# A change to a kernel

A Trainium2 kernel in raw Bass. Each change is traced through the code before it is run; then its result is given, and at the end why.

## The inputs

From the reference program:

~~~python
D_MODEL = 1024
BATCH = 1
SEQ = 256
DEPTH = 1
EPS = 1e-5
ROPE_THETA = 10000.0
GLA_HEADS = 4
GLA_DK = 64
GLA_DV = 128
GLA_GATE_RANK = 16
GLA_GATE_TEMP = 16.0
GLA_CHUNK = 64
GLA_QK = GLA_HEADS * GLA_DK
GLA_V = GLA_HEADS * GLA_DV
DIL_PAIRS = ((128, 1), (512, 4), (2048, 16))
DIL_GROUPS = 3
DIL_HEADS = 4
DIL_HEAD_DIM = 128
DIL_BLOCK = 128
DIL_W = DIL_GROUPS * DIL_HEADS * DIL_HEAD_DIM
DIL_OUT = DIL_HEADS * DIL_HEAD_DIM
N_BRANCHES = 2
MEM_LEN = 256
XATTN_HEADS = 4
XATTN_HEAD_DIM = 128
N_EXPERTS = 32
TOP_K = 4
D_FF = D_MODEL
SWIGLU_ALPHA = 1.702
SWIGLU_LIMIT = 7.0
MOE_BLOCK = 256
IN_SIZES = (GLA_QK, GLA_QK, GLA_V, GLA_V, GLA_GATE_RANK, DIL_W, DIL_W, DIL_W)
D_IN = 2 * GLA_QK + 2 * GLA_V + GLA_GATE_RANK + 3 * DIL_W
kernel_name = "hybrid_gla_dilated_moe_block"
~~~

The reference program's inputs, by name, type and shape:

~~~text
x: float32 [1, 256, 1024]
mem: float32 [1, 256, 1024]
positions: int32 [1, 256]
norm1_g: float32 [1, 1024]
w_in: float32 [1, 1024, 6160]
w_gla_a2: float32 [1, 16, 256]
b_gla_a2: float32 [1, 256]
gla_norm_g: float32 [1, 512]
w_branch_gla: float32 [1, 512, 1024]
w_branch_dil: float32 [1, 512, 1024]
w_branch_gate: float32 [1, 1024, 2048]
b_branch_gate: float32 [1, 2048]
w_mix_out: float32 [1, 1024, 1024]
norm2_g: float32 [1, 1024]
mem_norm_g: float32 [1, 1024]
w_xq: float32 [1, 1024, 512]
w_xkv: float32 [1, 1024, 1024]
w_xo: float32 [1, 512, 1024]
norm3_g: float32 [1, 1024]
w_router: float32 [1, 1024, 32]
b_router: float32 [1, 32]
w_gate: float32 [1, 32, 1024, 1024]
b_gate: float32 [1, 32, 1024]
w_up: float32 [1, 32, 1024, 1024]
b_up: float32 [1, 32, 1024]
w_down: float32 [1, 32, 1024, 1024]
b_down: float32 [1, 32, 1024]
final_norm_g: float32 [1024]
~~~

## The kernel

This version passes the check below. Parts that the changes do not touch are left out, as marked.

~~~python
from collections import namedtuple
from contextlib import ExitStack
import numpy as np
import concourse.bass as bass
from concourse import mybir
F32 = mybir.dt.float32
F16 = mybir.dt.float16
I32 = mybir.dt.int32
U32 = mybir.dt.uint32
ALU = mybir.AluOpType
ACT = mybir.ActivationFunctionType
AX = mybir.AxisListType.X
P = 128
T = 256
TT = T // P
D = 1024
C = D // P
# ... lines 18 to 20 left out
GH = 4
DH = 128
NG = 3
NH = 4
SUB = 32
NSUB = P // SUB
# ... lines 27 to 36 left out
ATT_SCALE = DH ** -0.5
TWO_PI_HI = 6.28125
TWO_PI_LO = 2 * np.pi - TWO_PI_HI
MAGIC = 12582912.0
UNIT = 2048
NSLOT = 8
WIDE = 2 * UNIT
EARLY = 3
BANKS = 8
HALVES = ["q_g", "k_g", "v_g0", "v_g1", "r_g0", "r_g1"]
HALVES += [f"{k}{g}{a}" for k in ("q_d", "k_d", "v_d") for g in range(NG) for a in range(2)]
HALVES += [f"eg{q}" for q in range(8)] + ["xk0", "gla0", "dil0", "gla1", "dil1", "xk1"]
HALVES += [f"mix{q}" for q in range(4)] + ["xv0", "xv1", "xq0", "xq1", "xo0", "xo1"]
HALF = UNIT
WS = 64.0
# ... lines 52 to 69 stand in the diff
FILLS += ["xv10", "xq0", "xv11", "xq1", "xs0", "xs1", "xs2", "xs3", "xt0", "xt1", "xt2", "xpv0", "xt3", "xpv1"]
FILLS += [f"xo{n}{t}" for n in range(2) for t in range(TT)]
FILLS += [f"f_T{i}" for i in range(4)] + ["rt", "rl", "pos", "all"]
assert len(set(FILLS)) == len(FILLS)
LAST_FILL = {k: k for k in HALVES if k in FILLS}
LAST_FILL.update({"gla0": "bg1", "dil0": "bd1", "gla1": "bg3", "dil1": "bd3", "xv1": "xv11",
                  "xo0": "xo01", "xo1": "xo11"})
_N = FILLS.index("f_T0")
BANK = {f: i % BANKS if i < _N else (i - _N) % 4 for i, f in enumerate(FILLS)}
TURN = {f: sum(BANK[e] == BANK[f] for e in FILLS[:i]) for i, f in enumerate(FILLS)}
USES = [sum(BANK[f] == b for f in FILLS) for b in range(BANKS)]
ExpertSems = namedtuple("ExpertSems", [
# ... lines 82 to 84 left out
def _program(nc, A, out):
    ctx = ExitStack()
    with ctx:
        def sb(name, shape, dt=F32):
            return ctx.enter_context(nc.sbuf_tensor(name, shape, dt))
        def sem(name):
            return ctx.enter_context(nc.semaphore(name))
        ring = sb("ring", [P, NSLOT * WIDE])
# ... lines 93 to 99 left out
        ident = sb("ident", [P, P])
# ... lines 101 to 104 left out
        vT = sb("vT", [P, 44])
# ... lines 106 to 113 left out
        st = sb("st", [P, 64])
# ... lines 115 to 128 left out
        qr = region(ring, at, NG * 2, 2, T)
        kr = region(ring, at + 3072, NG * 2, 2, T)
        vd = region(ring, at + 6144, TT, NG * NH * DH)
        brows = region(ring, at + 6144, 2, D)
        kS = region(ring, at + 9216, 2, TT, NSUB, P)
        S = region(ring, at + 11264, 2, 9 * P)
# ... lines 135 to 138 left out
        og = region(ring, at + 17408, TT, GH * P)
# ... lines 140 to 149 left out
        def rotary_cut(u, part, i):
            src = raw[u % EARLY].rearrange("p (c i n) -> p c i n", c=2 * C, i=2)
            dst = cut[u % EARLY].rearrange("p k (i c n) -> p k i c n", i=2, c=2 * C)
            return dst[:, part, i], src[:, :, i]
        aT = parts(reg_a, 0, C)
# ... lines 155 to 182 left out
        ogT = parts(reg_o, 0, 4)
        odT = parts(reg_o, 1024, 4)
# ... lines 185 to 190 left out
        qS = region(reg_l, 2048, 2, T)
        qX = region(reg_l, 2560, 2, P)
        kX = region(reg_l, 2816, 2, P)
# ... lines 194 to 210 left out
        pt = [ctx.enter_context(nc.psum_tensor(f"bank{b}", [P, 512], F32)) for b in range(BANKS)]
# ... lines 212 to 214 left out
        half_ld = [sem(f"half_ld{s}") for s in range(EARLY)]
# ... lines 216 to 221 left out
        dve_chain, act_chain, pool_chain = sem("dve_chain"), sem("act_chain"), sem("pool_chain")
# ... lines 223 to 227 left out
        s_ready, s_exp, s_prob, merged_sum, merged_ready = (sem(n) for n in
            ("s_ready", "s_exp", "s_prob", "merged_sum", "merged_ready"))
# ... lines 230 to 236 left out
        def expert_sems(prefix):
# ... lines 238 to 241 left out
            return ExpertSems(late_ld=[sem(f"{prefix}late_ld{s}") for s in range(NSLOT)], **z)
# ... lines 243 to 246 left out
        def emptied(eng, name):
            eng.wait_ge(free[BANK[name]], TURN[name] + 1)
        def chain(eng, s):
            count = [0]
            def link(ins):
                count[0] += 1
                ins.then_inc(s, 1)
                eng.wait_ge(s, count[0])
# ... lines 255 to 318 left out
        def _(sp):
# ... lines 320 to 339 left out
            def dense_left(i):
                u = max(u for u in range(len(HALVES)) if u % EARLY == i % EARLY)
                if i < EARLY:
                    sp.wait_ge(w_low, u + 1)
                else:
                    take(sp, LAST_FILL[HALVES[u]])
            first = [0]
            def first_units(n):
                for v in range(first[0], first[0] + n):
                    i = (v + EARLY) % NSLOT
                    if v == 0:
                        take(sp, "pv1")
                    elif i < EARLY:
                        dense_left(2 * i)
                        dense_left(2 * i + 1)
                    load(v, v // UPE, first_round, True)
                first[0] += n
            for u, name in enumerate(HALVES):
                if u == 1:
                    sp.wait_ge(ld_rows, 16 * 5)
                if u >= EARLY:
# ... lines 361 to 367 stand in the diff
            load(SPARE, SPARE // UPE, first_round, True)
            first_units(NSLOT - first[0])
            for piece in range(4):
                if piece < 3:
                    sp.wait_ge(first_round.gu_used, piece + 1)
                else:
                    sp.wait_ge(first_round.h_full, 1)
                for v in FIRST_PIECES:
                    load(v, v // UPE, first_round, True, piece, 4)
            for v in range(SPARE + 3, per):
                before = v - NSLOT - 1
                unit_left(before if before < SPARE else before + 1, 0, first_round)
                load(v, v // UPE, first_round, True)
            def body(n, k, z, last=False):
                for v in range(per - UPE if last else per):
                    unit_left(v - NSLOT, k * EG, z)
                    load(v, n * EG + v // UPE, z)
                if last:
                    for pair in ((0, 1), (2, 3), (4,), (5,)):
                        units = [per - UPE + i for i in pair]
                        for v in units:
                            unit_left(v - NSLOT, k * EG, z)
# ... lines 390 to 394 left out
            with sp.If(more > 0):
                with sp.Fori(0, ROUNDS - 1) as r:
                    with sp.Fori(0, GROUPS) as n:
                        sp.wait_ge(more_rounds.group_done, r * GROUPS + n + 1)
                        for v in range(per):
                            if v >= NSLOT:
                                unit_left(v - NSLOT, (r * GROUPS + n) * EG, more_rounds)
# ... lines 402 to 414 left out
        def _(pool):
# ... lines 416 to 439 left out
            pool.memset(kS, 0.0).then_inc(consts, 1)
# ... lines 441 to 472 left out
        def _(act):
# ... lines 474 to 482 left out
            def free_bank(name):
                return free[BANK[name]]
            halves = [0]
            def cut_ahead(name, ahead=2):
                while halves[0] < min(HALVES.index(name) + ahead + 1, len(HALVES)):
                    u = halves[0]
                    halves[0] += 1
                    act.wait_ge(half_ld[u % EARLY], 16 * (u // EARLY + 1))
                    if u >= EARLY:
                        take(act, LAST_FILL[HALVES[u - EARLY]])
                    if HALVES[u][:3] in ("q_d", "k_d"):
                        for i in range(2):
                            dst, src = rotary_cut(u, 0, i)
                            ins = act.activation(dst, src, ACT.Copy, scale=WS)
                    else:
                        ins = act.activation(cut[u % EARLY][:, 0, :], raw[u % EARLY], ACT.Copy, scale=WS)
                    ins.then_inc(w_high, 1)
            def high(dst, src, scale):
                act.activation(dst, src, ACT.Copy, scale=scale).then_inc(x_high, 1)
            def high_T(prefix, q, dst, gain):
                b = take(act, f"{prefix}{q}")
                for i in range(2):
                    high(dst[:, 0, 2 * q + i, :], b[:, i * T:(i + 1) * T], gain[:, 2 * q + i:2 * q + i + 1])
            def squares(norm, src, junk, t, part, n):
                act.activation(junk[:, t, part * n:(part + 1) * n], src[:, t, part * n:(part + 1) * n], ACT.Square,
                               accum_out=ssq[:, norm, t, part:part + 1]).then_inc(norm_ss, 1)
# ... lines 509 to 521 left out
            for name, dst in (("q_g", qg), ("k_g", kg)):
# ... lines 523 to 526 left out
                unscaled(dst.rearrange("p a b -> p (a b)"), b[:]).then_inc(free_bank(name), 1)
            b = take(act, "alr")
            act.wait_ge(consts, 9)
            act.activation(alr[0:16, :], b[0:16, 0:T], ACT.Copy, scale=1 / WS).then_inc(free_bank("alr"), 1)
# ... lines 531 to 534 left out
            for a in range(2):
                cut_ahead(f"v_g{a}")
                b = take(act, f"v_g{a}")
                unscaled(vg[:, :, a * 256:(a + 1) * 256], two_tiles(b)).then_inc(free_bank(f"v_g{a}"), 1)
# ... lines 539 to 551 left out
            copy(B.rearrange("p a b -> p (a b)"), b[:]).then_inc(free_bank("cum"), 1)
            act.wait_ge(anchors, 1)
            for fc in range(2):
                for t in range(TT):
                    if not (fc and t):
                        cut_ahead(f"k_d{fc}{t}")
                    for i in range(NSUB):
                        a0 = t * P + i * SUB
# ... lines 560 to 564 left out
            act.activation(qX, B[:, :, P:T], ACT.Exp).then_inc(gla_exp, 1)
# ... lines 566 to 569 left out
            cut_ahead("k_d21")
            for g in range(NG):
                for a in range(2):
                    cut_ahead(f"v_d{g}{a}")
                    b = take(act, f"v_d{g}{a}")
                    o = g * 512 + a * 256
                    unscaled(vd[:, :, o:o + 256], two_tiles(b)).then_inc(free_bank(f"v_d{g}{a}"), 1)
                if g == 1:
                    for q in range(4):
                        high_T("m_T", q, memT, vT[:, 8:16])
            for t in range(TT):
                b = take(act, f"go{t}")
                for hd in range(GH):
                    act.activation(og[:, t, hd * P:(hd + 1) * P], b[:, hd * P:(hd + 1) * P], ACT.Square,
                                   accum_out=st[:, 8 + t * 4 + hd:9 + t * 4 + hd]).then_inc(go_ss, 1)
            def softmax_exp(hd):
                act.wait_ge(s_ready, hd + 1)
                for t, (c0, c1) in enumerate(((0, 3 * P), (3 * P, 9 * P))):
                    act.activation(S[:, hd % 2, c0:c1], S[:, hd % 2, c0:c1], ACT.Exp, scale=ATT_SCALE,
                                   bias=st[:, 36 + 2 * (hd % 2) + t:37 + 2 * (hd % 2) + t],
                                   accum_out=st[:, 40 + 2 * (hd % 2) + t:41 + 2 * (hd % 2) + t]).then_inc(s_exp, 1)
            def probs_T(hd):
                for g in range(2):
                    b = take(act, f"pt{hd}{g}")
                    copy(PT[:, hd % 2, g, :], b[:, 0:3 * P]).then_inc(free_bank(f"pt{hd}{g}"), 1)
            def branch_gates(q):
                cut_ahead(f"eg{q}")
                b = take(act, f"eg{q}")
                for i in range(2):
                    c = 2 * q + i
                    ins = act.activation(gates[:, c, :], b[:, i * T:(i + 1) * T], ACT.Tanh, scale=0.5 / WS,
                                         bias=vT[:, 28 + c:29 + c])
                ins.then_inc(free_bank(f"eg{q}"), 1)
# ... lines 603 to 627 stand in the diff
                act.wait_ge(merged_sum, q + 1)
                high(mergedT[:, 0, 2 * q:2 * q + 2, :].rearrange("p a b -> p (a b)"),
                     gates[:, 2 * q:2 * q + 2, :].rearrange("p a b -> p (a b)"), 0.5 / WS)
            x_keys(1)
            for q in range(4):
                cut_ahead(f"mix{q}")
                emptied(act, f"mix{q}")
                for t in range(TT):
                    squares(2, h, xn, t, q, 256)
            cut_ahead("xv0")
            b = take(act, "xv0")
            unscaled(xv[:, :, 0:256], two_tiles(b)).then_inc(free_bank("xv0"), 1)
            for q in range(4):
                high_T("c_T", q, aT, vT[:, 16:24])
            cut_ahead("xv1")
            def x_values(t):
                b = take(act, f"xv1{t}")
                unscaled(xv[:, t, 256:512], b[:, 0:256]).then_inc(free_bank(f"xv1{t}"), 1)
            def x_queries(a):
                b = take(act, f"xq{a}")
                unscaled(xq[:, 2 * a:2 * a + 2, :].rearrange("p a b -> p (a b)"), b[:])\
                    .then_inc(free_bank(f"xq{a}"), 1)
# ... lines 650 to 652 left out
            cut_ahead("xq1")
            x_queries(1)
            def x_exp(hd):
                act.wait_ge(xs_max, hd + 1)
                b = pt[BANK[f"xs{hd}"]]
                for t in range(TT):
                    act.activation(xP[:, hd, t, :], b[:, t * M:(t + 1) * M], ACT.Exp, scale=ATT_SCALE,
                                   bias=st[:, 44 + 2 * (hd % 2) + t:45 + 2 * (hd % 2) + t],
                                   accum_out=st[:, 48 + 2 * (hd % 2) + t:49 + 2 * (hd % 2) + t])\
                        .then_inc(xs_exp if t == 0 else free_bank(f"xs{hd}"), 1)
            def x_probs_T(hd):
                b = take(act, f"xt{hd}")
                copy(xPT[:, hd].rearrange("p a b -> p (a b)"), b[:]).then_inc(free_bank(f"xt{hd}"), 1)
# ... lines 666 to 679 left out
            def routed_T(q):
# ... lines 681 to 684 left out
                ins.then_inc(free_bank(f"f_T{q}"), 1)
# ... lines 686 to 697 left out
            for t in range(TT):
                act.activation(g4[:, t, :], top[:, t, 0:TOPK], ACT.Exp, bias=st[:, 52 + t:53 + t],
                               accum_out=st[:, 54 + t:55 + t]).then_inc(top_exp, 1)
            b = take(act, "all")
            act.activation(totals, b[:, 0:E], ACT.Relu, scale=0.5 / SLOTS, bias=neg_half[:, 0:1],
                           accum_out=st[:, 60:61]).then_inc(free_bank("all"), 1)
            def body(n, k, z, first, last):
# ... lines 705 to 711 left out
                for j in range(EG):
                    if first and j == 1:
                        act.wait_ge(gT_full, 1)
                        copy(gateT[0:E, :], pt[3][0:E, 0:T]).then_inc(gT_done, 1)
                    act.wait_ge(z.h_full, k * 2 * EG + (2 * j + 1))
                    copy(hs[:, 0:4].rearrange("p c q -> p (c q)"), pt[0][:]).then_inc(z.hs_act, 1)
                    if j == 0:
                        act.wait_ge(z.selT_full, 2 * k + 1)
                        copy(selT[:, 0:2].rearrange("p e t s -> p (e t s)"), pt[2][:]).then_inc(z.selT_act, 1)
# ... lines 721 to 725 left out
                    copy(y, pt[2][:]).then_inc(z.y_ready, 1)
            expert_groups(act, body)
            for t in range(TT):
                for i in range(2):
# ... lines 730 to 732 left out
                    act.activation(xn[:, t, i * 512:(i + 1) * 512], pt[4 + 2 * t + i][:], ACT.Square,
                                   accum_out=st[:, 56 + 2 * t + i:57 + 2 * t + i]).then_inc(fin_ss, 1)
        LINKS = 3 * 2 * EG
        @block.vector
        def _(dve):
            link = chain(dve, dve_chain)
            roots = [0]
            def rsqrt_mean(dst, src, n):
                dve.tensor_scalar(dst, src, 1.0 / n, EPS, ALU.mult, ALU.add).then_inc(root_asked, 1)
                roots[0] += 1
                dve.wait_ge(root_done, roots[0])
            def free_bank(name):
                return free[BANK[name]]
            squared, halves, highs = [0], [0], [0]
            def cut_ahead(name, ahead=2):
                while halves[0] < min(HALVES.index(name) + ahead + 1, len(HALVES)):
                    u = halves[0]
                    halves[0] += 1
                    dve.wait_ge(w_high, u + 1)
                    if HALVES[u][:3] in ("q_d", "k_d"):
                        for i in range(2):
                            dst, src = rotary_cut(u, 1, i)
                            ins = dve.scalar_tensor_tensor(dst, src, WS, rotary_cut(u, 0, i)[0],
                                                           ALU.mult, ALU.subtract)
                    else:
                        ins = dve.scalar_tensor_tensor(cut[u % EARLY][:, 1, :], raw[u % EARLY], WS,
                                                       cut[u % EARLY][:, 0, :], ALU.mult, ALU.subtract)
                    ins.then_inc(w_low, 1)
# ... lines 761 to 764 left out
            def low_T(prefix, q, dst, gain):
                b = take(dve, f"{prefix}{q}")
                highs[0] += 1
                for i in range(2):
                    c = 2 * q + i
                    highs[0] -= i
                    ins = low(dst[:, 1, c, :], b[:, i * T:(i + 1) * T], gain[:, c:c + 1], dst[:, 0, c, :])
                ins.then_inc(free_bank(f"{prefix}{q}"), 1)
# ... lines 773 to 789 left out
            dve.tensor_scalar(vT[:, 28:44], b[:, 28:44], 0.5, None, ALU.mult).then_inc(free_bank("vec"), 1)
# ... lines 791 to 826 left out
            for a in range(2):
# ... lines 828 to 831 left out
                dve.scalar_tensor_tensor(v, v, 1.0, b[:].rearrange("p (t n) -> p t n", t=TT), ALU.add, ALU.mult)\
                    .then_inc(free_bank(f"r_g{a}"), 1)
            b = take(dve, "lg")
            dve.wait_ge(ln_ready, 1)
            dve.scalar_tensor_tensor(la.rearrange("p a b -> p (a b)"), b[:], 0.0,
                                     lnz.rearrange("p a b -> p (a b)"), ALU.min, ALU.subtract)\
                .then_inc(free_bank("lg"), 1)
            def rotary(name, dst, before):
# ... lines 840 to 846 left out
                dve.tensor_tensor(dst[:, 0, :], rot[:, 0, 0, :], rot[:, 1, 1, :], ALU.subtract)
                dve.tensor_tensor(dst[:, 1, :], rot[:, 0, 1, :], rot[:, 1, 0, :], ALU.add)\
                    .then_inc(free_bank(name), 1)
# ... lines 850 to 852 left out
            for g in range(NG):
                for a in range(2):
                    rotary(f"q_d{g}{a}", qr[:, 2 * g + a], before)
                    before = f"q_d{g}{a}"
            b = take(dve, "bias")
            dve.tensor_copy(bT[:].rearrange("p a c e -> p (a c e)"), b[:]).then_inc(free_bank("bias"), 1)
            emptied(dve, "cum")
            dve.tensor_scalar(st[:, 16:32].rearrange("p (f i) -> p f i", f=2),
                              B[:, :, SUB // 2::SUB], -1.0, None, ALU.mult).then_inc(anchors, 1)
            def rotary_keys(g, before):
                for a in range(2):
                    rotary(f"k_d{g}{a}", kr[:, 2 * g + a], before)
# ... lines 865 to 869 left out
            emptied(dve, "q_g")
            emptied(dve, "k_g")
            dve.scalar_tensor_tensor(qS, qS, 16 * GLA_SCALE, qg, ALU.mult, ALU.mult)
            dve.scalar_tensor_tensor(qX, qX, GLA_SCALE, qg[:, :, P:T], ALU.mult, ALU.mult)
            dve.tensor_tensor(kX, kX, kg[:, :, 0:P], ALU.mult)
            for t in range(TT):
                for i in range(NSUB):
                    n = (i + 1) * SUB
                    ins = dve.tensor_tensor(kS[:, :, t, i, 0:n], kS[:, :, t, i, 0:n], kg[:, :, t * P:t * P + n],
                                            ALU.mult)
            ins.then_inc(gla_qk, 1)
# ... lines 881 to 887 stand in the diff
                dve.tensor_copy(scT[:, hd, 2 * P:3 * P], b[:, 2 * P:3 * P]).then_inc(free_bank(f"gs{hd}"), 1)
            for q in range(4):
                low_T("m_T", q, memT, vT[:, 8:16])
            for a in range(2):
                cut_ahead(f"v_d2{a}")
            for t in range(TT):
                dve.wait_ge(go_ss, 4 * t + 4)
                rsqrt_mean(st[:, 8 + 4 * t:12 + 4 * t], st[:, 8 + 4 * t:12 + 4 * t], P)
                b = pt[BANK[f"go{t}"]]
                for hd in range(GH):
                    sl = slice(hd * P, (hd + 1) * P)
                    ins = dve.scalar_tensor_tensor(og[:, t, sl], b[:, sl], st[:, 8 + 4 * t + hd:9 + 4 * t + hd],
                                                   sr[:, t, sl], ALU.mult, ALU.mult)
                ins.then_inc(free_bank(f"go{t}"), 1)
# ... lines 902 to 924 stand in the diff
                dve.wait_ge(s_exp, 2 * hd + 2)
                link(dve.reciprocal(st[:, 40 + 2 * i:42 + 2 * i], st[:, 40 + 2 * i:42 + 2 * i]))
                dve.tensor_scalar(S[:, i, 0:3 * P], S[:, i, 0:3 * P], st[:, 40 + 2 * i:41 + 2 * i], None, ALU.mult)
                dve.tensor_scalar(S[:, i, 3 * P:9 * P], S[:, i, 3 * P:9 * P], st[:, 41 + 2 * i:42 + 2 * i], None,
                                  ALU.mult).then_inc(s_prob, 1)
            def probs_T(hd):
                b = take(dve, f"pt{hd}2")
                dve.tensor_copy(PT[:, hd % 2, 2, :], b[:, 0:3 * P]).then_inc(free_bank(f"pt{hd}2"), 1)
            def out_low(name, dst, a):
# ... lines 934 to 954 stand in the diff
                    b = take(dve, f"bg{q}")
                    if q == 0:
                        emptied(dve, "eg7")
                    g0 = gates[:, 2 * q:2 * q + 2, :].rearrange("p a b -> p (a b)")
                    dve.scalar_tensor_tensor(g0, g0, 1.0, b[:], ALU.add, ALU.mult).then_inc(free_bank(f"bg{q}"), 1)
                cut_ahead(f"dil{i}")
                for q in (2 * i, 2 * i + 1):
                    b = take(dve, f"bd{q}")
                    g0 = gates[:, 2 * q:2 * q + 2, :].rearrange("p a b -> p (a b)")
                    g1 = gates[:, 8 + 2 * q:10 + 2 * q, :].rearrange("p a b -> p (a b)")
                    dve.scalar_tensor_tensor(g1, g1, 1.0, b[:], ALU.add, ALU.mult).then_inc(free_bank(f"bd{q}"), 1)
                    emptied(dve, f"bd{q}")
                    dve.tensor_tensor(g0, g0, g1, ALU.add).then_inc(merged_sum, 1)
                    m = mergedT[:, :, 2 * q:2 * q + 2, :].rearrange("p k a b -> p k (a b)")
                    low(m[:, 1], g0, 0.5 / WS, m[:, 0]).then_inc(merged_ready, 1)
            cut_ahead("xk1")
            for q in range(4):
                cut_ahead(f"mix{q}")
                b = take(dve, f"mix{q}")
                hh = h[:, :, q * 256:(q + 1) * 256]
                dve.scalar_tensor_tensor(hh, b[:].rearrange("p (t n) -> p t n", t=TT), 1 / WS, hh, ALU.mult, ALU.add)\
                    .then_inc(free_bank(f"mix{q}"), 1)
            normed(2, 4, lambda t: h[:, t, :], lambda t: xn[:, t, :], 4)
            cut_ahead("xv0")
            for q in range(4):
                low_T("c_T", q, aT, vT[:, 16:24])
            cut_ahead("xv1")
            def x_max(hd):
# ... lines 983 to 986 left out
                dve.tensor_scalar(st[:, 44 + 2 * i:46 + 2 * i], m, -ATT_SCALE, None, ALU.mult)\
# ... lines 988 to 1006 left out
            for n in range(2):
                cut_ahead(f"xo{n}")
                for t in range(TT):
                    b = take(dve, f"xo{n}{t}")
                    hh = h[:, t, n * 512:(n + 1) * 512]
                    dve.scalar_tensor_tensor(hh, b[:], 1 / WS, hh, ALU.mult, ALU.add)\
                        .then_inc(free_bank(f"xo{n}{t}"), 1)
            dve.wait_ge(ld_route, 48)
            def routed_T(q):
                b = take(dve, f"f_T{q}")
                dve.tensor_tensor(fT[:, 2 * q:2 * q + 2, :], b[:].rearrange("p (a b) -> p a b", a=2),
                                  bc(g3[:, 2 * q:2 * q + 2], T), ALU.mult).then_inc(free_bank(f"f_T{q}"), 1)
# ... lines 1019 to 1029 left out
            dve.tensor_scalar(st[:, 6:8], st[:, 6:8], 1.0 / D, EPS, ALU.mult, ALU.add).then_inc(root_asked, 1)
# ... lines 1031 to 1033 left out
            dve.tensor_copy(rtp, b[:, 0:T]).then_inc(free_bank("rt"), 1)
# ... lines 1035 to 1039 left out
            ins.then_inc(free_bank("rl"), 1)
# ... lines 1041 to 1058 left out
            dve.memset(st[:, 61:62], 0.0).then_inc(free_bank("pos"), 1)
# ... lines 1060 to 1067 left out
            def body(n, k, z, first, last):
# ... lines 1069 to 1093 left out
                for j in range(EG):
                    e = n * EG + j
                    def hidden():
                        dve.wait_ge(z.h_full, k * 2 * EG + (2 * j + 2))
                        dve.tensor_copy(hs[:, 4:8].rearrange("p c q -> p (c q)"), pt[1][:]).then_inc(z.hs_dve, 1)
# ... lines 1099 to 1105 left out
                    for i in range(2):
# ... lines 1107 to 1117 left out
                        dve.scalar_tensor_tensor(l_sb[:, cc, :], l_sb[:, cc, :], 1.0, g_sb[:, cc, :],
                                                 ALU.add, ALU.mult).then_inc(z.lin_chain, 1)
# ... lines 1120 to 1124 left out
            def before_round(r):
                dve.wait_ge(round_chain, r + 1)
                dve.tensor_scalar(place, place, -float(SLOTS), None, ALU.add).then_inc(round_chain, 1)
                dve.wait_ge(round_chain, r + 2)
                dve.memset(st[:, 62:63], 0.0)
            def after_rounds():
                dve.tensor_scalar(place, place, float(SLOTS * (ROUNDS - 1)), None, ALU.add).then_inc(round_chain, 1)
# ... lines 1132 to 1136 left out
            def asked(t):
# ... lines 1138 to 1140 left out
                dve.tensor_scalar(v, v, 1.0 / D, EPS, ALU.mult, ALU.add).then_inc(root_asked, 1)
# ... lines 1142 to 1158 left out
        def _(pe):
            mm = pe.matmul
            def fill(name):
                if TURN[name]:
                    pe.wait_ge(free[BANK[name]], TURN[name])
                return pt[BANK[name]]
            def filled(ins, name):
                ins.then_inc(full[BANK[name]], 1)
            def weights(name):
                u = HALVES.index(name)
                pe.wait_ge(w_low, u + 1)
                return cut[u % EARLY].rearrange("p k (c n) -> p k c n", n=SRC[name].shape[2])
            PASSES = ((0, 0), (0, 1), (1, 0))
            def feature_major(name, w, rhs, nk, col=0, chunk_ready=None):
                b = fill(name)
                for i in range(2):
                    o = col + i * P
                    for c in range(nk):
                        if chunk_ready and i == 0:
                            chunk_ready(c)
                        for k, (pw, px) in enumerate(PASSES):
                            ins = mm(b[:, i * T:(i + 1) * T], w[:, pw, c, o:o + P], rhs[:, px, c, :],
                                     start=(c == 0 and k == 0), stop=(c == nk - 1 and k == 2))
                filled(ins, name)
# ... lines 1183 to 1229 left out
            for t in range(TT):
                ins = mm(b[:, t * T:(t + 1) * T], alr[0:17, t * P:(t + 1) * P], w2[0:17, :], start=True, stop=True)
            filled(ins, "lg")
            def rotary_halves(name):
                pe.wait_ge(w_low, HALVES.index(name) + 1)
                w = paired(HALVES.index(name))
                b = fill(name)
                for i in range(2):
                    for c in range(C):
                        for k, (pw, px) in enumerate(PASSES):
                            ins = mm(b[:, i * T:(i + 1) * T], w[:, pw, i, c, :], aT[:, px, c, :],
                                     start=(c == 0 and k == 0), stop=(c == C - 1 and k == 2))
                filled(ins, name)
            for g in range(NG):
# ... lines 1244 to 1246 left out
            b = fill("bias")
            for k in range(2):
                for c in range(C):
                    o = (k * C + c) * E
                    ins = pe.transpose(b[:, o:o + E], brows[0:E, k, c * P:(c + 1) * P], ident[0:E, 0:E])
            filled(ins, "bias")
            b = fill("cum")
            emptied(pe, "lg")
            for fc in range(2):
                for t in range(TT):
                    ins = mm(b[:, fc * T + t * P:fc * T + (t + 1) * P], la[:, t, fc * P:(fc + 1) * P], tri16[:],
                             start=True, stop=True)
            filled(ins, "cum")
            for g in range(NG):
                for a in range(2):
                    rotary_halves(f"k_d{g}{a}")
# ... lines 1263 to 1277 stand in the diff
            emptied(pe, "gs3")
            emptied(pe, "v_g1")
            for t in range(TT):
                b = fill(f"go{t}")
                for hd in range(GH):
                    sl = slice(hd * P, (hd + 1) * P)
                    ins = mm(b[:, sl], scT[:, hd, t * P:(t + 1) * P], vg[:, t, sl], start=True, stop=(t == 0))
# ... lines 1285 to 1307 stand in the diff
                    b = fill(f"pt{hd}{g}")
                    for i, c0 in enumerate((g * P, 3 * P + g * T, 3 * P + g * T + P)):
                        ins = pe.transpose(b[:, i * P:(i + 1) * P], S[:, hd % 2, c0:c0 + P], ident[:])
                    filled(ins, f"pt{hd}{g}")
            def dil_out(a):
                b = fill(f"pv{a}")
                for i in range(2):
                    hd = 2 * a + i
                    for g in range(NG):
                        emptied(pe, f"pt{hd}{g}")
                        mm(b[:, i * T:(i + 1) * T], vd[:, 0, g * 512 + hd * P:g * 512 + (hd + 1) * P],
                           PT[:, i, g, 0:T], start=(g == 0), stop=False)
                    for g in range(NG):
# ... lines 1321 to 1350 stand in the diff
                for k, half, src in (("bg", "gla", ogT), ("bd", "dil", odT)):
                    if k == "bd" and i == 0:
                        emptied(pe, "pv0")
                        emptied(pe, "pv1")
                    w = weights(f"{half}{i}")
                    for j in range(2):
                        feature_major(f"{k}{2 * i + j}", w, src, 4, j * 256)
            feature_major("xk1", weights("xk1"), memT, C)
            for q in range(4):
                token_major(f"mix{q}", weights(f"mix{q}"), mergedT, C, (0, 1), 256,
                            chunk_ready=None if q else merged_pairs)
            token_major("xv0", weights("xv0"), memT, C, (0, 1), 256)
            norm_transposes("c_T", lambda t, c: xn[:, t, c * P:(c + 1) * P], 6)
            w_xv1 = weights("xv1")
            token_major("xv10", w_xv1, memT, C, (0,), 256)
            feature_major("xq0", weights("xq0"), aT, C, chunk_ready=pairs_ready("c_T"))
            token_major("xv11", w_xv1, memT, C, (1,), 256)
            def x_scores(hd):
                emptied(pe, f"xq{hd // 2}")
                b = fill(f"xs{hd}")
                for t in range(TT):
                    ins = mm(b[:, t * M:(t + 1) * M], xq[:, hd, t * P:(t + 1) * P], xk[:, hd, :], start=True,
                             stop=True)
                filled(ins, f"xs{hd}")
            def x_transposes(hd):
                pe.wait_ge(xs_prob, hd + 1)
                b = fill(f"xt{hd}")
                for s in range(2):
                    for t in range(TT):
                        ins = pe.transpose(b[:, s * T + t * P:s * T + (t + 1) * P],
                                           xP[:, hd, t, s * P:(s + 1) * P], ident[:])
                filled(ins, f"xt{hd}")
# ... lines 1383 to 1462 left out
            def body(n, k, z, first, last):
# ... lines 1464 to 1494 left out
                def loaded(v, n, c):
# ... lines 1496 to 1498 left out
                    if c == i * n // pieces:
# ... lines 1500 to 1503 left out
                        else:
                            pe.wait_ge(done, k * (16 * per // NSLOT) + count)
# ... lines 1506 to 1596 left out
~~~

## The check

Each version is built for the chip and then run in the instruction-level simulator with its race detector on. The run must end, and the outputs must be finite and agree with the reference within bounds. A version can fail by a data race, a semaphore race, a deadlock, NaN or inf, wrong values, a read of memory that it has not written, or a refusal by the build. The simulator fills memory that was never written with NaN and refuses most reads of bytes that still belong to an earlier tile.

## Change 1, to the kernel above

~~~diff
--- before.py
+++ after.py
@@ -52,18 +52,14 @@
 FILLS = ["vec"] + [f"x_T{i}" for i in range(4)] + ["q_g", "k_g", "alr", "v_g0", "v_g1", "r_g0", "r_g1", "lg"]
 FILLS += [f"q_d{g}{a}" for g in range(NG) for a in range(2)] + ["bias", "cum"]
 FILLS += [f"k_d{g}{a}" for g in range(NG) for a in range(2)]
-for _h in range(GH):
-    FILLS += [f"v_d{_h // 2}{_h % 2}", f"gs{_h}"]
+for _h in range(0, GH, 2):
+    FILLS += [f"v_d{_h // 2}{_a}" for _a in range(2)] + [f"gs{_h}", f"gs{_h + 1}"]
 FILLS += [f"m_T{i}" for i in range(4)] + ["v_d20", "v_d21", "go0", "go1"]
-for _h in range(NH):
-    FILLS += [f"s{_h}0", f"s{_h}1a", f"s{_h}1b", f"eg{2 * _h}", f"eg{2 * _h + 1}"]
-    if _h == 0:
-        FILLS += ["gt0", "gt1"]
-    else:
-        FILLS += [f"pt{_h - 1}{g}" for g in range(NG)]
-    if _h == 2:
-        FILLS += ["pv0"]
-FILLS += ["xk0"] + [f"pt3{g}" for g in range(NG)] + ["pv1"]
+for _h in range(0, NH, 2):
+    FILLS += [f"s{_h + _i}{_k}" for _k in ("0", "1a", "1b") for _i in range(2)] + [f"eg{_h}", f"eg{_h + 1}"]
+    FILLS += ["gt0", "gt1"] if _h == 0 else ["pv0"]
+    FILLS += [f"pt{_h + _i}{g}" for _i in range(2) for g in range(NG)]
+FILLS += ["eg4", "pv1", "eg5", "eg6", "eg7", "xk0"]
 for _i in range(2):
     FILLS += [f"bg{2 * _i}", f"bg{2 * _i + 1}", f"bd{2 * _i}", f"bd{2 * _i + 1}"]
 FILLS += ["xk1"] + [f"mix{q}" for q in range(4)] + ["xv0"] + [f"c_T{i}" for i in range(4)]
@@ -361,7 +357,7 @@
                     sp.wait_ge(w_low, u - EARLY + 1)
                 sp.dma_start(raw[u % EARLY].rearrange("p (c n) -> p c n", n=SRC[name].shape[2]), SRC[name])\
                     .then_inc(half_ld[u % EARLY], 16)
-                if u >= HALVES.index("mix0") and (u - HALVES.index("mix0")) % 2 == 0:
+                if u >= HALVES.index("gla1") and (u - HALVES.index("gla1")) % 2 == 0 and first[0] < NSLOT - EARLY:
                     first_units(1)
             per = UPE * EG
             take(sp, "xs3")
@@ -603,25 +599,30 @@
             def out_T(a):
                 b = take(act, f"pv{a}")
                 high(odT[:, 0, 2 * a:2 * a + 2, :].rearrange("p a b -> p (a b)"), b[:], 1.0)
-            for hd in range(NH):
-                softmax_exp(hd)
-                branch_gates(2 * hd)
-                branch_gates(2 * hd + 1)
-                if hd == 0:
-                    for q in range(2):
-                        high_T("gt", q, ogT, vT[:, 24:28])
-                else:
-                    probs_T(hd - 1)
-                if hd == 2:
-                    out_T(0)
+            def heads(a):
+                for hd in (2 * a, 2 * a + 1):
+                    softmax_exp(hd)
+                for q in (2 * a, 2 * a + 1):
+                    branch_gates(q)
+            heads(0)
+            for q in range(2):
+                high_T("gt", q, ogT, vT[:, 24:28])
+            probs_T(0)
+            probs_T(1)
+            heads(1)
+            out_T(0)
+            probs_T(2)
+            probs_T(3)
+            branch_gates(4)
+            out_T(1)
+            for q in range(5, 8):
+                branch_gates(q)
             def x_keys(a):
                 cut_ahead(f"xk{a}")
                 b = take(act, f"xk{a}")
                 unscaled(xk[:, 2 * a:2 * a + 2, :].rearrange("p a b -> p (a b)"), b[:])\
                     .then_inc(free_bank(f"xk{a}"), 1)
             x_keys(0)
-            probs_T(3)
-            out_T(1)
             for q in range(4):
                 if q % 2 == 0:
                     cut_ahead(f"dil{q // 2}")
@@ -881,7 +882,9 @@
             rotary_keys(2, before)
             normed(1, 1, lambda t: memx[:, t, :], lambda t: memx[:, t, :], 2)
             for hd in range(GH):
-                cut_ahead(f"v_d{hd // 2}{hd % 2}")
+                if hd % 2 == 0:
+                    cut_ahead(f"v_d{hd // 2}0")
+                    cut_ahead(f"v_d{hd // 2}1")
                 b = take(dve, f"gs{hd}")
                 dve.tensor_tensor(scT[:, hd, 0:2 * P].rearrange("p (a b) -> p a b", a=2),
                                   b[:, 0:2 * P].rearrange("p (a b) -> p a b", a=2), mid(tri16[:], 2), ALU.mult)
@@ -902,23 +905,24 @@
             maskf = masks[:].rearrange("p m s -> p (m s)")
             def scores(hd):
                 i = hd % 2
+                m = 32 + 12 * i
                 dve.wait_ge(masks_ready, 4)
                 b = take(dve, f"s{hd}0")
                 dve.tensor_tensor_reduce(out=S[:, i, 0:3 * P].rearrange("p (g s) -> p g s", g=NG),
                                          in0=b[:, 0:3 * P].rearrange("p (g s) -> p g s", g=NG),
                                          in1=masks[:, 1::2, :], scale=1.0, scalar=-3e38, op0=ALU.add, op1=ALU.max,
-                                         accum_out=st[:, 32:33]).then_inc(free_bank(f"s{hd}0"), 1)
+                                         accum_out=st[:, m:m + 1]).then_inc(free_bank(f"s{hd}0"), 1)
                 b = take(dve, f"s{hd}1a")
                 dve.tensor_tensor_reduce(out=S[:, i, 3 * P:7 * P], in0=b[:], in1=maskf[:, 0:4 * P], scale=1.0,
-                                         scalar=-3e38, op0=ALU.add, op1=ALU.max, accum_out=st[:, 33:34])\
+                                         scalar=-3e38, op0=ALU.add, op1=ALU.max, accum_out=st[:, m + 1:m + 2])\
                     .then_inc(free_bank(f"s{hd}1a"), 1)
                 b = take(dve, f"s{hd}1b")
                 dve.tensor_tensor_reduce(out=S[:, i, 7 * P:9 * P], in0=b[:, 0:2 * P], in1=maskf[:, 4 * P:6 * P],
                                          scale=1.0, scalar=-3e38, op0=ALU.add, op1=ALU.max,
-                                         accum_out=st[:, 34:35]).then_inc(free_bank(f"s{hd}1b"), 1)
+                                         accum_out=st[:, m + 2:m + 3]).then_inc(free_bank(f"s{hd}1b"), 1)
                 emptied(dve, f"s{hd}1b")
-                link(dve.tensor_tensor(st[:, 33:34], st[:, 33:34], st[:, 34:35], ALU.max))
-                dve.tensor_scalar(st[:, 36 + 2 * i:38 + 2 * i], st[:, 32:34], -ATT_SCALE, None, ALU.mult)\
+                link(dve.tensor_tensor(st[:, m + 1:m + 2], st[:, m + 1:m + 2], st[:, m + 2:m + 3], ALU.max))
+                dve.tensor_scalar(st[:, 36 + 2 * i:38 + 2 * i], st[:, m:m + 2], -ATT_SCALE, None, ALU.mult)\
                     .then_inc(s_ready, 1)
             def probs(hd):
                 i = hd % 2
@@ -934,21 +938,27 @@
                 b = take(dve, name)
                 low(dst[:, 1, 2 * a:2 * a + 2, :].rearrange("p a b -> p (a b)"), b[:], 1.0,
                     dst[:, 0, 2 * a:2 * a + 2, :].rearrange("p a b -> p (a b)")).then_inc(free_bank(name), 1)
-            for hd in range(NH):
-                scores(hd)
-                cut_ahead(f"eg{2 * hd}")
-                probs(hd)
-                cut_ahead(f"eg{2 * hd + 1}")
-                if hd == 0:
-                    for q in range(2):
-                        low_T("gt", q, ogT, vT[:, 24:28])
-                else:
-                    probs_T(hd - 1)
-                if hd == 2:
-                    out_low("pv0", odT, 0)
+            def heads(a):
+                for hd in (2 * a, 2 * a + 1):
+                    scores(hd)
+                cut_ahead(f"eg{2 * a}")
+                for hd in (2 * a, 2 * a + 1):
+                    probs(hd)
+                cut_ahead(f"eg{2 * a + 1}")
+            heads(0)
+            for q in range(2):
+                low_T("gt", q, ogT, vT[:, 24:28])
+            probs_T(0)
+            probs_T(1)
+            heads(1)
+            out_low("pv0", odT, 0)
+            probs_T(2)
+            probs_T(3)
+            cut_ahead("eg4")
+            out_low("pv1", odT, 1)
+            for q in range(5, 8):
+                cut_ahead(f"eg{q}")
             cut_ahead("xk0")
-            probs_T(3)
-            out_low("pv1", odT, 1)
             for i in range(2):
                 cut_ahead(f"gla{i}")
                 for q in (2 * i, 2 * i + 1):
@@ -1263,15 +1273,18 @@
             def v_dil(g, a):
                 token_major(f"v_d{g}{a}", weights(f"v_d{g}{a}"), aT, C, (0, 1), 256)
             pe.wait_ge(gla_qk, 1)
-            for hd in range(GH):
-                v_dil(hd // 2, hd % 2)
-                b = fill(f"gs{hd}")
-                hp, fc = slice(64 * (hd % 2), 64 * (hd % 2) + 64), hd // 2
+            for fc in range(2):
+                for a in range(2):
+                    v_dil(fc, a)
+                banks = [fill(f"gs{2 * fc + i}") for i in range(2)]
+                halves = [slice(64 * i, 64 * i + 64) for i in range(2)]
                 for t in range(TT):
-                    for i in range(NSUB):
-                        a0 = t * P + i * SUB
-                        mm(b[:, a0:a0 + SUB], kS[hp, fc, t, i, :], qS[hp, fc, a0:a0 + SUB], start=True, stop=True)
-                filled(mm(b[:, 2 * P:3 * P], kX[hp, fc, :], qX[hp, fc, :], start=True, stop=True), f"gs{hd}")
+                    for n in range(NSUB):
+                        a0 = t * P + n * SUB
+                        for b, hp in zip(banks, halves):
+                            mm(b[:, a0:a0 + SUB], kS[hp, fc, t, n, :], qS[hp, fc, a0:a0 + SUB], start=True, stop=True)
+                for i, (b, hp) in enumerate(zip(banks, halves)):
+                    filled(mm(b[:, 2 * P:3 * P], kX[hp, fc, :], qX[hp, fc, :], start=True, stop=True), f"gs{2 * fc + i}")
             norm_transposes("m_T", lambda t, c: memx[:, t, c * P:(c + 1) * P], 4)
             for a in range(2):
                 v_dil(2, a)
@@ -1285,23 +1298,21 @@
                     if t:
                         ins = mm(b[:, sl], scT[:, hd, 2 * P:3 * P], vg[:, 0, sl], start=False, stop=True)
                 filled(ins, f"go{t}")
-            def dil_scores(hd):
-                hp, a = slice(64 * (hd % 2), 64 * (hd % 2) + 64), hd // 2
-                def one(dst, g, t):
-                    for j in range(2):
-                        ins = mm(dst, qr[hp, 2 * g + a, j, t * P:(t + 1) * P], kr[hp, 2 * g + a, j, 0:(t + 1) * P],
-                                 start=(j == 0), stop=(j == 1))
-                    return ins
-                b = fill(f"s{hd}0")
-                for g in range(NG):
-                    ins = one(b[:, g * P:(g + 1) * P], g, 0)
-                filled(ins, f"s{hd}0")
-                b = fill(f"s{hd}1a")
-                for g in range(2):
-                    ins = one(b[:, g * T:(g + 1) * T], g, 1)
-                filled(ins, f"s{hd}1a")
-                b = fill(f"s{hd}1b")
-                filled(one(b[:, 0:T], 2, 1), f"s{hd}1b")
+            def dil_scores(a):
+                def both(name, tiles):
+                    heads = [(fill(f"s{2 * a + i}{name}"), slice(64 * i, 64 * i + 64)) for i in range(2)]
+                    o = 0
+                    for g, t in tiles:
+                        n = (t + 1) * P
+                        for j in range(2):
+                            last = [mm(b[:, o:o + n], qr[hp, 2 * g + a, j, t * P:(t + 1) * P], kr[hp, 2 * g + a, j, 0:n],
+                                       start=(j == 0), stop=(j == 1)) for b, hp in heads]
+                        o += n
+                    for i in range(2):
+                        filled(last[i], f"s{2 * a + i}{name}")
+                both("0", [(g, 0) for g in range(NG)])
+                both("1a", [(0, 1), (1, 1)])
+                both("1b", [(2, 1)])
             def dil_transposes(hd):
                 pe.wait_ge(s_prob, hd + 1)
                 for g in range(NG):
@@ -1321,30 +1332,35 @@
                         ins = mm(b[:, i * T + P:(i + 1) * T], vd[:, 1, g * 512 + hd * P:g * 512 + (hd + 1) * P],
                                  PT[:, i, g, T:3 * P], start=False, stop=(g == NG - 1))
                 filled(ins, f"pv{a}")
-            for hd in range(NH):
-                dil_scores(hd)
-                for q in (2 * hd, 2 * hd + 1):
-                    feature_major(f"eg{q}", weights(f"eg{q}"), aT, C)
-                if hd == 0:
-                    emptied(pe, "go0")
-                    emptied(pe, "go1")
-                    for q in range(2):
-                        b = fill(f"gt{q}")
-                        for i in range(2):
-                            for t in range(TT):
-                                c = 2 * q + i
-                                ins = pe.transpose(b[:, i * T + t * P:i * T + (t + 1) * P],
-                                                   og[:, t, c * P:(c + 1) * P], ident[:])
-                        filled(ins, f"gt{q}")
-                else:
-                    dil_transposes(hd - 1)
-                if hd == 2:
-                    dil_out(0)
+            def branch(q):
+                feature_major(f"eg{q}", weights(f"eg{q}"), aT, C)
+            dil_scores(0)
+            branch(0)
+            branch(1)
+            emptied(pe, "go0")
+            emptied(pe, "go1")
+            for q in range(2):
+                b = fill(f"gt{q}")
+                for i in range(2):
+                    for t in range(TT):
+                        c = 2 * q + i
+                        ins = pe.transpose(b[:, i * T + t * P:i * T + (t + 1) * P], og[:, t, c * P:(c + 1) * P], ident[:])
+                filled(ins, f"gt{q}")
+            dil_transposes(0)
+            dil_transposes(1)
+            dil_scores(1)
+            branch(2)
+            branch(3)
+            dil_out(0)
+            dil_transposes(2)
+            dil_transposes(3)
+            branch(4)
+            dil_out(1)
+            for q in range(5, 8):
+                branch(q)
             for q in range(4):
                 emptied(pe, f"m_T{q}")
             feature_major("xk0", weights("xk0"), memT, C)
-            dil_transposes(3)
-            dil_out(1)
             emptied(pe, "gt0")
             emptied(pe, "gt1")
             for i in range(2):
~~~

### Trace

1. The hunks, in order.
 - FILLS: reorders v_d/gs, s/eg/gt/pt/pv, eg4–7 and xk0, so BANK or TURN changes for most of those names.
 - SP: expert units start at `gla1` instead of `mix0`, capped at 5, into ring slots 3–7.
 - ACT: heads in pairs; touches S, gates, ogT, PT, odT.
 - DVE gs: the `cut_ahead` calls are paired.
 - DVE scores: maxima go to st 32–34 or 44–46.
 - DVE heads: paired order.
 - PE gs: two heads interleaved over two banks.
 - PE `dil_scores`: two heads interleaved.
 - PE main order: pairs, with pv1 before eg5.

2. Fill numbering. vec 0, x_T 1–4, q_g 5 to lg 12, q_d 13–18, bias 19, cum 20, k_d 21–26. New: v_d00 27, v_d01 28, gs0 29, gs1 30, v_d10 31, v_d11 32, gs2 33, gs3 34, m_T 35–38, v_d20 39, v_d21 40, go 41–42. Then s00 43, s10 44, s01a 45, s11a 46, s01b 47, s11b 48, eg0 49, eg1 50, gt 51–52, pt0x 53–55, pt1x 56–58, s20 59, s30 60, s21a 61, s31a 62, s21b 63, s31b 64, eg2 65, eg3 66, pv0 67, pt2x 68–70, pt3x 71–73, eg4 74, pv1 75, eg5–7 76–78, xk0 79, bg0 80. The set of names is unchanged, so the assertion holds and everything from bg0 on keeps its bank.

3. Does PE call `fill` in this order? `v_dil(fc,0)`, `v_dil(fc,1)`, then two gs fills: yes. `both("0")`, `both("1a")`, `both("1b")` fill head 2a, then 2a+1: yes. Then eg0, eg1, gt0, gt1, pt0x, pt1x, scores(1), eg2, eg3, pv0, pt2x, pt3x, eg4, pv1, eg5–7, xk0. Each line agrees.

4. Can a fill wait for ever? Fill i needs fill i-8 freed.
 - gs0 29 needs k_d00 (DVE, done); m_T2 37 needs gs0, m_T3 38 needs gs1.
 - go0 41 needs gs2. s00 43 needs m_T0. s01b 47 needs v_d20 (ACT, before its go squares).
 - gt0 51 needs s00, gt1 52 needs s10: DVE runs `scores(0)` and `scores(1)` before anything that depends on gt.
 - pt11 57 needs eg0 and pt12 58 needs eg1, freed by ACT `branch_gates(0)` and `(1)`, which precede ACT's gt and pt takes.
 - s21a 61 needs pt00, s31b 64 needs pt10: both ACT `probs_T`, before `heads(1)`. s21b 63 needs pt02, DVE.
 - pv0 67 needs s20. pt32 73 needs eg2, freed in ACT `heads(1)`. eg4 74 needs eg3. pv1 75 needs pv0, freed by DVE `out_low`. eg5 76 needs pt20, eg7 78 needs pt22, xk0 79 needs pt30, bg0 80 needs pt31, bd1 83 needs pv1.
 Every releaser precedes, on its own queue, any take of the later fill.

5. The cut ring. `cut_ahead(X)` casts through X+2, and ACT takes LAST_FILL of X-1.
 - DVE `cut_ahead("v_d01")` before gs0 waits for w_high of v_d11; ACT casts it after v_d00 is full, and PE makes v_d00 first. This closes.
 - For fc=1, v_d21 needs v_d10 full, which PE makes before gs2.
 - In `heads(0)`, DVE waits for eg2's high half after both scores; ACT's `branch_gates(0)` follows `softmax_exp(1)`, which needs s_ready 2, already given. eg3 needs eg0 full; PE has eg0's and eg1's low halves from `cut_ahead("v_d20")` and `("v_d21")`.
 - In `heads(1)`, eg4 needs eg1 full and eg5 needs eg2 full. PE's eg4 weights come from DVE `cut_ahead("eg2")`.
 - Tail: DVE `cut_ahead("eg4")` wants eg6, which ACT casts after `probs_T(3)` once eg3 is full; then pv1. eg7 needs eg4, xk0 needs eg5, gla0 needs eg6, dil0 needs eg7. No cycle.

6. Counters. s_ready, s_exp and s_prob advance in head order 0,1,2,3 on one engine each. `probs(0)` waits s_exp 2 while it may reach 4: a lower bound met only by ACT's ordered increments. x_high: ACT highs are gt0, gt1, pv0, pv1; DVE lows come in the same order, so `highs` still matches.

7. Does S[:,0] get overwritten by `scores(2)` while PE transposes head 0? DVE takes pt02 and pt12 in `probs_T(0)` and `(1)` first. The Trainium skill's tensor-engine page says MATMULs complete in program order, so pt12 full covers all transposes of both heads. Safe.

8. PT[:,i] is rewritten by heads 2 and 3. ACT calls `out_T(0)` and DVE `out_low("pv0",…)` before their own `probs_T(2)`; both wait for pv0 full, after the last PT read of pair 0. `dil_out` waits on `emptied(pt…)` for each head. Ordered.

9. i=1 uses 44–46; negated maxima are 36–39, sums 40–43, so ACT's accesses to 36–43 do not meet 44–46. Later `x_max` writes 44–47, on DVE itself, long after `scores(3)`. Columns m and m+1 are both written before `st[:, m:m + 2]` is read; the `emptied` and `link` waits cover s1b and the max, and the write of m stands ahead of them on the same FIFO queue. Other st users on omitted lines cannot be listed.

10. Two row halves at once. Heads use partitions 0–63 and 64–127, so different row tiles. The PSUM page of the Trainium skill forbids two row tiles in one bank at the same time. Pairs are adjacent fills: gs0 bank 5, gs1 bank 6; s00 bank 3, s10 bank 4; s21b 63 bank 7, s31b 64 bank 0. Never the same bank. Could the next row-64 stream meet a row-0 stream in one bank? Bank reuse passes through `fill`, which waits for the reader.

11. Accumulation. In `both`, each bank sees j=0 with start, then j=1, before the next column range begins. A later start clears bits only over finished ranges. `o` goes 0,128,256 for "0", 0,256 for "1a", 0 for "1b", matching the old slices. `last` ends as the final j=1 matmul of each bank, so `filled` counts each once.

12. SP units. Halves from gla1: gla1, xk1, mix1, mix3, xv1 give v=0..4, slots 3..7; the cap 5 stops there, and the later `first_units(NSLOT - first[0])` loads 3 as before. Could `take(sp, "pv1")` stall the loads PE needs? At gla1 SP has waited for w_low of xk0, which DVE does at `cut_ahead("eg6")`, after `out_low("pv1")`; pv1 is already full.

13. Are slots 3–7 dead once pv1 is full? Taking the regions to start at slot 3, since v=0 loads there, qr, kr, vd, kS and S run from at to at+13568, og from at+17408. The last readers are the score matmuls, the pt3 transposes, pv1's vd reads and the gt transposes, all ahead of pv1 on PE. Now after pv1: eg5–7 and xk0, which read cut, aT (reg_a) and memT. memT is also read by xv0, and the old version put v=0..2 down with no wait on xv0, v=4 only behind xv1's low cast, so memT in those slots would have raced already. What lies in 13568–17408 and beyond 18432 is on omitted lines. Slots 6 and 7 now load earlier (w_low of mix0 and mix2), so a merge-phase buffer there would matter; gates (4096 words) does not fit either gap, and mergedT would have collided with mix3 before.

14. xk0 and eg4–7 are written later than before, and `emptied(dve, "eg7")` still covers all gates because ACT writes them in order.

15. Forecast: the changed order is consistent on PE, ACT, DVE and SP. The riskiest new access is the earlier expert load into slots 3–7, closed for the visible regions by `take(sp, "pv1")`; next are the paired row-tile matmuls, closed by adjacent fills in distinct banks. A pass is expected, the remaining doubt being the omitted ring regions.

Verdict before the run: it passes the check (chance of passing: 87 in 100).

### Result

The version passed the check. It also gave the right result on a Trainium2 chip.

## Why change 1 passed

A near version failed with a data race:

~~~text
RaceCondition: Single-core race (core 0)
WRITE(st) without proper synchronization with prior op READ(st) which is DVE instruction #182, but this WRITE is only synchronized with DVE instructions through #181.
Prior Instruction I-1629 : DVE TensorScalarPtr wait:S[dve_chain]>=36 out=[dt.float32@st_set+36:[[64, 128], [1, 2]]] in=[dt.float32@st_set+32:[[64, 128], [1, 2]], -0.08838834764831845] op0=AluOpType.mult reverse0=False op1=AluOpType.bypass reverse1=False apply_transpose=False is_tensor_scalar_addr=False is_scalar_tensor_tensor=False is_tensor_tensor_scan=False negate_second_output=False  update:S[s_ready]++1
[cut]
~~~

From that version to this one:

~~~diff
--- before.py
+++ after.py
@@ -906,4 +906,5 @@
             def scores(hd):
                 i = hd % 2
+                m = 32 + 12 * i
                 dve.wait_ge(masks_ready, 4)
                 b = take(dve, f"s{hd}0")
@@ -911,16 +912,16 @@
                                          in0=b[:, 0:3 * P].rearrange("p (g s) -> p g s", g=NG),
                                          in1=masks[:, 1::2, :], scale=1.0, scalar=-3e38, op0=ALU.add, op1=ALU.max,
-                                         accum_out=st[:, 32:33]).then_inc(free_bank(f"s{hd}0"), 1)
+                                         accum_out=st[:, m:m + 1]).then_inc(free_bank(f"s{hd}0"), 1)
                 b = take(dve, f"s{hd}1a")
                 dve.tensor_tensor_reduce(out=S[:, i, 3 * P:7 * P], in0=b[:], in1=maskf[:, 0:4 * P], scale=1.0,
-                                         scalar=-3e38, op0=ALU.add, op1=ALU.max, accum_out=st[:, 33:34])\
+                                         scalar=-3e38, op0=ALU.add, op1=ALU.max, accum_out=st[:, m + 1:m + 2])\
                     .then_inc(free_bank(f"s{hd}1a"), 1)
                 b = take(dve, f"s{hd}1b")
                 dve.tensor_tensor_reduce(out=S[:, i, 7 * P:9 * P], in0=b[:, 0:2 * P], in1=maskf[:, 4 * P:6 * P],
                                          scale=1.0, scalar=-3e38, op0=ALU.add, op1=ALU.max,
-                                         accum_out=st[:, 34:35]).then_inc(free_bank(f"s{hd}1b"), 1)
+                                         accum_out=st[:, m + 2:m + 3]).then_inc(free_bank(f"s{hd}1b"), 1)
                 emptied(dve, f"s{hd}1b")
-                link(dve.tensor_tensor(st[:, 33:34], st[:, 33:34], st[:, 34:35], ALU.max))
-                dve.tensor_scalar(st[:, 36 + 2 * i:38 + 2 * i], st[:, 32:34], -ATT_SCALE, None, ALU.mult)\
+                link(dve.tensor_tensor(st[:, m + 1:m + 2], st[:, m + 1:m + 2], st[:, m + 2:m + 3], ALU.max))
+                dve.tensor_scalar(st[:, 36 + 2 * i:38 + 2 * i], st[:, m:m + 2], -ATT_SCALE, None, ALU.mult)\
                     .then_inc(s_ready, 1)
             def probs(hd):
~~~

The easiest place to break was the pairing in DVE `heads(a)`, which now runs `scores(2 * a)` and `scores(2 * a + 1)` back to back. Before the change, `probs(hd)` stood between two `scores` calls. Its `dve.wait_ge(s_exp, 2 * hd + 2)` waits for ACT, which starts only after `act.wait_ge(s_ready, hd + 1)`. DVE therefore knew that the closing `tensor_scalar` had read the maxima before the next head overwrote them.

The near version paired the heads but kept columns 32–34 for both. Its message names the read: DVE #182, reading `st_set+32` into `st_set+36` and raising `s_ready`. A later WRITE of `st` was synchronized only through #181. The part of the message shown does not name the writer. It is likely the odd head's first reduction, with `accum_out=st[:, 32:33]`; +36 means an even head.

`m = 32 + 12 * i` gives the odd head 44–46. Columns 32–34 return only in `scores(2)`, after `probs(0)` has waited for `s_exp` 2. Columns 44–46 return in `scores(3)`, after `probs(1)` has waited for 4.

The deciding rule comes from the message: between two compute instructions on DVE, a write needs a wait or an explicit drain that covers an earlier read of the same bytes, even though both are on one engine. The Trainium skill measures stale read-after-write on that engine. The near version on a chip: not run.

The trace in hindsight. The forecast was right. Step 9 came nearest: it gives the odd head 44–46 and finds that ACT's accesses to 36–43 do not meet them. It never asks what orders one head's read of its maxima against the next write of the same columns, which was the near version's fault. Its "long after `scores(3)`" for `x_max` names distance; the ordering line is the wait in `probs(3)` for `s_exp` 8. Recounted fills, banks, semaphore values and ring offsets agree. Step 13 assumed that the regions start at slot 3 and left gaps on unprinted lines; the pass settles those ring doubts for the simulator, and the chip gave the right result.

To carry over. When two iterations that shared scratch columns are made adjacent on one engine, check which cross-engine wait used to separate the last read of those columns from their next write, and whether separate columns or another wait replaces it.
